# A change to a kernel

A Trainium2 kernel in raw Bass. Each change is traced through the code before it is run; then its result is given, and at the end why.

## The inputs

From the reference program:

~~~python
D_MODEL = 1024
BATCH = 1
SEQ = 512
DEPTH = 1
DEC_BATCH = 8
DEC_SEQ = 1
PAST_LEN = 4096
PAGE_SIZE = 128
MIX_DIM = D_MODEL
CONV_DIM = MIX_DIM // 2
CONV_GROUPS = 8
CONV_WIDTH = 3
RET_DIM = MIX_DIM - CONV_DIM
RET_HEADS = 4
RET_DK = RET_DIM // RET_HEADS
RET_DV = RET_DIM // RET_HEADS
RET_CHUNK = 128
ROPE_BASE = 10000.0
IN_PROJ_DIM = 3 * CONV_DIM + 4 * RET_DIM
N_GROUPS = 4
EXPERTS_PER_GROUP = 8
N_EXPERTS = N_GROUPS * EXPERTS_PER_GROUP
TOP_K_INNER = 2
D_FF_EXPERT = D_MODEL // 2
PLE_DIM = 256
EPS = 1e-6
kernel_name = 'hymba_conv_retention_hmoe_step'
_drawn_inputs = setup_inputs
def setup_inputs(seed: int = 0) -> dict:
    key = jax.random.key(seed)
    ks = jax.random.split(key, 24)
    nrm = jax.random.normal
    f32 = jnp.float32
    D = D_MODEL
    return {
        'x_prompt': nrm(ks[0], (BATCH, SEQ, D), f32),
        'x_sample': nrm(ks[1], (DEC_BATCH, DEC_SEQ, D), f32),
        'state_conv': nrm(ks[2], (DEPTH, DEC_BATCH, CONV_WIDTH - 1, CONV_DIM), f32),
        'state_ret': 0.5 * nrm(ks[3], (DEPTH, DEC_BATCH, RET_HEADS, RET_DK, RET_DV), f32),
        'p_prompt': nrm(ks[4], (DEPTH, BATCH, SEQ, PLE_DIM), f32),
        'p_sample': nrm(ks[5], (DEPTH, DEC_BATCH, DEC_SEQ, PLE_DIM), f32),
        'g_mix': 1.0 + 0.01 * nrm(ks[6], (DEPTH, D), f32),
        'w_in': nrm(ks[7], (DEPTH, D, IN_PROJ_DIM), f32) * D ** -0.5,
        'conv_w': nrm(ks[8], (DEPTH, CONV_WIDTH, CONV_DIM), f32) * CONV_WIDTH ** -0.5,
        'ret_gn': 1.0 + 0.01 * nrm(ks[9], (DEPTH, RET_DIM), f32),
        'w_o': nrm(ks[10], (DEPTH, MIX_DIM, D), f32) * MIX_DIM ** -0.5,
        'g_ffn': 1.0 + 0.01 * nrm(ks[11], (DEPTH, D), f32),
        'w_router_group': nrm(ks[12], (DEPTH, D, N_GROUPS), f32) * D ** -0.5,
        'b_router_group': 0.01 * nrm(ks[13], (DEPTH, N_GROUPS), f32),
        'w_router_expert': nrm(ks[14], (DEPTH, D, N_EXPERTS), f32) * D ** -0.5,
        'b_router_expert': 0.01 * nrm(ks[15], (DEPTH, N_GROUPS, EXPERTS_PER_GROUP), f32),
        'w_gate': nrm(ks[16], (DEPTH, N_EXPERTS, D, D_FF_EXPERT), f32) * D ** -0.5,
        'w_up': nrm(ks[17], (DEPTH, N_EXPERTS, D, D_FF_EXPERT), f32) * D ** -0.5,
        'w_down': nrm(ks[18], (DEPTH, N_EXPERTS, D_FF_EXPERT, D), f32) * D_FF_EXPERT ** -0.5,
        'g_ple': 1.0 + 0.01 * nrm(ks[19], (DEPTH, D), f32),
        'w_ple_proj': nrm(ks[20], (DEPTH, PLE_DIM, D), f32) * PLE_DIM ** -0.5,
        'w_ple_gate': nrm(ks[21], (DEPTH, D, D), f32) * D ** -0.5,
        'g_final': 1.0 + 0.01 * nrm(ks[22], (D,), f32),
    }
def setup_inputs(seed=0):
    import zlib
    import numpy as np
    out = dict(_drawn_inputs(seed))
    spreads = {}
    factors = {'ret_gn': 5.629,
     'g_ffn': 3.086,
     'b_router_group': 7.672,
     'b_router_expert': 4.426,
     'g_ple': 8.0,
     'g_final': 5.586}
    for name, (base, spread) in spreads.items():
        noise = np.random.default_rng([zlib.crc32(name.encode()), seed]).standard_normal(out[name].shape)
        drawn = base * np.exp(spread * noise) if base else spread * noise
        out[name] = __import__('jax').numpy.asarray(drawn.astype(out[name].dtype))
    for name, factor in factors.items():
        out[name] = (out[name] * factor).astype(out[name].dtype)
    return out
~~~

## The kernel

This version passes the check below. Parts that the changes do not touch are left out, as marked.

~~~python
from contextlib import ExitStack
import numpy as np
import concourse.bass as bass
from concourse import mybir
F32 = mybir.dt.float32
F32R = mybir.dt.float32r
F16 = mybir.dt.float16
I32 = mybir.dt.int32
ALU = mybir.AluOpType
ACT = mybir.ActivationFunctionType
AX = mybir.AxisListType
P = 128
D = 1024
KD = D // P
SEQ = 512
NB = 8
T = SEQ + NB
HALF = T // 2
TILES = [(t * P, min(P, T - t * P)) for t in range(5)]
NT = len(TILES)
PAST = 4096
H = 4
CC = 4
WIN_UNITS = 7
NG, EPG = 4, 8
NE = NG * EPG
NR = NG + NE
FF = 512
PLE = 256
EPS = 1e-6
ROWS = 64
OVER = 2 * T // ROWS
NTILE = NE + OVER
NOWHERE = 4096.0
RING = 6
UNIT = 4096
SCALE = float(P) ** -0.5
# ... lines 38 to 64 left out
READERS = dict(buf="D", x="D", q="AD", k="AD", v="A", vt="A", g="A", vb="D", so="D", ot="D", scA="D", scB="D", kt="D", pv="A",
               st="A", mn="DA", vr="AD", gc="A", hc="D", gb="D", co="A", wo="D", xt="A", rt="A", lg="D",
               pt="A", pp="A", rk="D", tot="D", ix="D", u="D", pa="A", pb="A", pg="A")
JOBS = job_list()
CHUNKS = [j for j in JOBS if j[0] in ("q", "k", "v", "g", "gc", "hc", "gb")]
UNIT_OF = dict(q=0, v=1, k=2, g=3, gc=4, hc=5, gb=6)
TAIL_TILES = [NT - 1] + list(range(NT - 1))
TAIL = [("u", 0), ("u", 1), ("pg", 0)]
for _n in range(1, NT):
    TAIL += [("pa", _n)] + ([("u", _n + 1)] if _n + 1 < NT else []) + [("pb", _n)]
GATES = [_job for _job in TAIL if _job[0] != "u"]
def gates(n):
    return sum(_job[1] < n for _job in GATES)
class Plan:
    def __init__(self, jobs):
        self.jobs = jobs
        self.at = {j: n for n, j in enumerate(jobs)}
    def pe(self, job):
        return self.at[job] + 1
    def count(self, engine, n):
        return sum(engine in READERS[k] for k, _ in self.jobs[:n + 1])
    def done(self, engine, job):
        return self.count(engine, self.at[job])
    def free(self, n):
        return (self.jobs[n - 4], READERS[self.jobs[n - 4][0]]) if n >= 4 else (None, "")
HEAD, REST = Plan(JOBS), Plan(TAIL)
WO_HIGH = {("hc", 2): (0,), ("gb", 2): (1,), ("hc", 3): (2, 3)}
HEAD_SLOT = [0, 1, 2, 3, 0, 1, 2, 3, 0]
FIRST_SLOTS, SECOND_SLOTS, PAIR_SLOTS = [4, 5, 1, 2, 3, 0], [None, None, 1, 4, 5, 0], [2, 3, 1, 4, 5, 0]
GATE_SLOTS = PAIR_SLOTS[0:2]
WO_PARTS = ((UNIT // 2, UNIT), (0, UNIT // 2))
WO_ORDER = [0, 4, 1, 2, 3]
def build(nc, a, o):
    y_rows = nc.dram_tensor("y_rows", [2 * T, D], F32, kind="Internal").ap()
    xn_rows = nc.dram_tensor("xn_rows", [T, D], F32, kind="Internal").ap()
# ... lines 100 to 102 left out
    with ExitStack() as ctx:
        def sb(name, shape, dt=F32):
            return ctx.enter_context(nc.sbuf_tensor(name, shape, dt))
        def sem(name):
            return ctx.enter_context(nc.semaphore(name))
        ps = ctx.enter_context(nc.psum_tensor("ps", [P, 8, 512], F32))
        psf = ps[:, :, :].rearrange("p b c -> p (b c)")
        def pair(n):
            return psf[:, (n % 4) * 1024:(n % 4) * 1024 + 1024]
        def halves(ap):
            return ap.rearrange("p (b c) -> p b c", b=2)[:, :, 0:HALF]
# ... lines 114 to 132 left out
        w_r = sb("w_r", [P, KD, NR])
        small = sb("small", [P, 256])
        stats = sb("stats", [P, 48])
        conv_hist = sb("conv_hist", [P, CC, NB, 2])
        new_z = sb("new_z", [P, CC, 10])
# ... lines 138 to 142 left out
        cuts = dict(gmix=8, gffn=8, gple=8, convw=12, gn=4, kdec=16, gam=4, bias=36, desc4=4, desc8=8, thr=8, live=5,
                    valp=10, half=1, nh2=1, eps=1, io48=NTILE)
        at, col = 0, {}
        for name, width in cuts.items():
            col[name] = small[:, at:at + width]
            at += width
        assert at <= 256
        uT = region_u[:, :].rearrange("p (k t) -> p k t", k=KD)
        def at_r(name, n, offset):
            return nc.alloc_sbuf_tensor_at(name, [P, n], F32R, offset=offset)
# ... lines 153 to 199 left out
        def scratch(n, dt=F32):
            words = n if dt == F32 else (n + 1) // 2
            ap = region_m[:, cursor[0]:cursor[0] + words]
            cursor[0] += words
            if dt != F32:
                ap = ap.bitcast(dt)
            return ap
# ... lines 207 to 242 left out
                  (region_m[:, spare_m:spare_m + 512], (2048, 2560)), (region_u[:, 3584:4096], (2560, 3072)),
                  (cos_t[:, 0:512], (3072, 3584)), (sin_t[:, 0:512], (3584, 4096))],
                 [(region_m[:, 0:512], (0, 512)), (region_z[:, 0:2048], (512, 2560)),
                  (region_v[:, 1024:2560], (2560, 4096))]]
        y_buf = [region_v[:, 0:2048], region_m[:, 0:2048]]
        u3T = [region_u[:, i * D:(i + 1) * D] for i in range(2)]
        gate = [region_u[:, 2 * D + i * D:3 * D + i * D] for i in range(2)]
        def gate_low(half, k):
            part, at = (gate_lo[0], k * 512) if half == 0 else (gate_lo_1[k // 4], k % 4 * 512)
            return part[:, at:at + 512]
        slot_filled = [sem(f"slot_filled{i}") for i in range(RING)]
        x_loaded = [sem(f"x_loaded{i}") for i in range(NT)]
        first_chunk = [sem(f"first_chunk{i}") for i in range(4)]
        pp_loaded = sem("pp_loaded")
        rope_loaded = sem("rope_loaded")
        w_hi_ready, w_lo_ready = sem("w_hi_ready"), sem("w_lo_ready")
        u_split = sem("u_split")
        consts_loaded = sem("consts_loaded")
        decay_loaded = sem("decay_loaded")
        state_loaded = [sem(f"state_loaded{i}") for i in range(4)]
        state_scaled = sem("state_scaled")
        state_stored = [sem(f"state_stored{i}") for i in range(4)]
        late_loaded, p_loaded = sem("late_loaded"), sem("p_loaded")
        wo_hi_ready, wo_lo_ready, ret_hi_ready, mix_split = (
            sem("wo_hi_ready"), [sem(f"wo_lo{i}_ready") for i in range(2)], sem("ret_hi_ready"), sem("mix_split"))
        route_loaded = sem("route_loaded")
        xn_stored = [sem(f"xn_stored{i}") for i in range(2)]
        misc_stored = sem("misc_stored")
        root_done = sem("root_done")
        rstd_done = sem("rstd_done")
        xs_done = sem("xs_done")
        act_step = sem("act_step")
        dve_step = sem("dve_step")
        pool_step = sem("pool_step")
        pool_turn, sp_turn = sem("pool_turn"), sem("sp_turn")
# ... lines 278 to 293 left out
        hy_done, hy_root, hy_rstd = sem("hy_done"), sem("hy_root"), sem("hy_rstd")
        gate_hi_ready, gate_lo_ready = sem("gate_hi_ready"), sem("gate_lo_ready")
        u3_ready, u3_hi_ready = sem("u3_ready"), sem("u3_hi_ready")
        pe_tail, act_tail, dve_tail = sem("pe_tail"), sem("act_tail"), sem("dve_tail")
        f_done, f_root, y_done, y_stored = sem("f_done"), sem("f_root"), sem("y_done"), sem("y_stored")
        def head_slot(n):
            return ring[:, HEAD_SLOT[n], :]
        def head_wait(eng, n):
            eng.wait_ge(slot_filled[HEAD_SLOT[n]], 16 * HEAD_SLOT[1:n + 1].count(HEAD_SLOT[n]))
        def chunk_of(n):
            kind, c = CHUNKS[n]
            return head_slot(UNIT_OF[kind])[:, c * D:(c + 1) * D]
        def pair_fill(i, j):
            slots = (FIRST_SLOTS, SECOND_SLOTS)[i] if isinstance(i, int) and i < 2 else PAIR_SLOTS
            slot = slots[j]
            fills = HEAD_SLOT[1:].count(slot) + 1 - int(slots is PAIR_SLOTS and slot in GATE_SLOTS)
            return slot, i * 16 + 16 * fills
        U_O = WIN_UNITS
        OVER_SLOTS = PAIR_SLOTS[2:5]
# ... lines 313 to 315 left out
        def _(sp):
            for t, (r0, m) in enumerate(TILES):
                sp.dma_start(xh[0:m, t, :], a["x"][r0:r0 + m, :]).then_inc(x_loaded[t], 16)
            for c in range(4):
                sp.dma_start(head_slot(0)[:, c * D:(c + 1) * D], a["w_in"][0, :, c * D:(c + 1) * D]).then_inc(
# ... lines 321 to 330 left out
            def load_first(*units):
                for j in units:
                    slot = FIRST_SLOTS[j]
                    sp.dma_start(ring[:, slot, :], a["w_exp"][j]).then_inc(slot_filled[slot], 16)
# ... lines 335 to 357 left out
            def load_pair(i):
                for j in range(6):
                    slot = PAIR_SLOTS[j]
                    if isinstance(i, int) and j < 2:
                        sp.wait_ge(gu_done, 2)
                    else:
                        sp.wait_ge(down_done if j % 3 == 2 else gu_done, i * 2 + (j // 3 - 1))
                    src = a["w_exp"][bass.ds(i * 6 + j, 1)].rearrange("a p c -> (a p) c")
                    sp.dma_start(ring[:, slot, :], src).then_inc(slot_filled[slot], 16)
# ... lines 367 to 402 left out
        def _(pool):
            def load_state(b):
                if b >= 4:
                    pool.wait_ge(state_stored[b % 4], 16 * (b // 4))
                    pool.wait_ge(pe_jobs, HEAD.pe(("so", 0)))
                pool.dma_start(state[b % 4].rearrange("p (h e) -> p h e", h=H), a["state_ret"][b].rearrange(
                    "h d e -> d h e")).then_inc(state_loaded[b % 4], 16)
            def low_half(n):
                pool.wait_ge(w_hi_ready, n + 1)
                if n >= 2:
                    pool.wait_ge(pe_jobs, HEAD.pe(CHUNKS[n - 2]))
                nc.gpsimd.tensor_tensor(w_lo[n % 2], chunk_of(n), w_hi[n % 2], ALU.subtract).then_inc(w_lo_ready, 1)
            gam = col["gam"].unsqueeze(2).to_broadcast([P, H, P])
            def scale_state(b):
                s3 = state[b % 4].rearrange("p (h e) -> p h e", h=H)
                pool.wait_ge(state_loaded[b % 4], 16 * (b // 4 + 1))
                nc.gpsimd.tensor_tensor(s3, s3, gam, ALU.mult).then_inc(state_scaled, 1)
            def store_state(b):
                pool.wait_ge(dve_jobs, HEAD.done("D", ("vb", b)))
                pool.dma_start(o["ret_s"][b].rearrange("h d e -> d h e"),
                               state[b % 4].rearrange("p (h e) -> p h e", h=H)).then_inc(state_stored[b % 4], 16)
            for n in range(len(CHUNKS)):
                low_half(n)
                if n < 4:
                    load_state(n)
                if n == 4:
                    pool.wait_ge(consts_loaded, 16 * 3)
                if 4 <= n < 8:
                    scale_state(n - 4)
                if n == 14:
                    for b in range(4):
                        store_state(b)
                if n == 15:
                    for b in range(4, NB):
                        load_state(b)
                    for b in range(4, NB):
                        scale_state(b)
                if n == 17:
                    for b in range(4, NB):
                        store_state(b)
            for q in range(2):
                at = slice(*WO_PARTS[q])
                pool.wait_ge(wo_hi_ready, 3 + q)
                nc.gpsimd.tensor_tensor(wo_lo[1][:, at], head_slot(U_O + 1)[:, at], wo_hi[1][:, at],
# ... lines 447 to 456 left out
            def store_rows(t):
                r0, m = TILES[t]
                n = WO_ORDER.index(t)
                pool.wait_ge(dve_jobs, HEAD.done("D", ("wo", t)))
                pool.dma_start(xn_rows[r0:r0 + m, :], xn[n % 2][0:m, :]).then_inc(xn_stored[n % 2], 16)
# ... lines 462 to 477 left out
            def copied(ins):
                steps[0] += 1
                ins.then_inc(pool_step, 1)
                pool.wait_ge(pool_step, steps[0])
            def start_gather(b, loaded):
                pool.sem_inc(pool_turn, 1)
                pool.indirect_dma_start(out=xg[b], out_offset=None, in_=xn_half,
                                        in_offset=bass.IndirectOffsetOnAxis(ap=gcol[:, b:b + 1], axis=0),
                                        bounds_check=2 * T - 1, oob_is_err=False).then_inc(loaded, 16)
            def start_scatter(b, stored):
                pool.sem_inc(pool_turn, 1)
                pool.indirect_dma_start(out=y_half, out_offset=bass.IndirectOffsetOnAxis(ap=scol[:, b:b + 1], axis=0),
                                        in_=out_sb[b], in_offset=None,
                                        bounds_check=4 * T - 1, oob_is_err=False).then_inc(stored, 16)
# ... lines 492 to 512 left out
            pair_of_experts(NE // 2 - 1, False)
            base = 2 * NE
            n_over = pool.value_load(over_expert[0:1, OVER:OVER + 1], min_val=0, max_val=OVER)
            with pool.If(n_over > 0):
                pool.wait_ge(out_stored[0], 16 * (NE // 2))
                pool.wait_ge(xg_loaded[0], 16 * (NE // 2))
                with pool.Fori(0, OVER) as q:
                    nc.gpsimd.tensor_copy(gcol[:, 0:1], index[:, bass.ds(q + NE, 1)]).then_inc(pool_step, 1)
                    nc.gpsimd.tensor_copy(scol[:, 0:1], index[:, bass.ds(q + NE + NTILE, 1)]).then_inc(pool_step, 1)
                    pool.wait_ge(pool_step, q * 2 + (base + 2))
                    start_gather(0, ov["xg"])
                    pool.wait_ge(ov["out"], q + 1)
                    start_scatter(0, ov["stored"])
                    pool.wait_ge(ov["stored"], q * 16 + 16)
            with pool.Else():
                pool.wait_ge(index_done, 1)
            for half, dst in enumerate((gate_lo[0][:, 2048:4096], gate_lo_1[1])):
                pool.wait_ge(gate_hi_ready, half * 2 + 2)
                nc.gpsimd.tensor_tensor(dst, ring[:, GATE_SLOTS[half], 2048:4096],
                                        gate_hi[half][:, 2048:4096], ALU.subtract).then_inc(gate_lo_ready, 1)
        @block.scalar
        def _(act):
            act.dma_start(small[:, 0:a["small"].shape[1]], a["small"]).then_inc(consts_loaded, 16)
            act.dma_start(ident[:, :], a["ident"]).then_inc(consts_loaded, 16)
            act.dma_start(buf_rows, a["state_conv"].rearrange("b r c -> (b r) c")).then_inc(consts_loaded, 16)
            steps = [0]
            def link(ins):
                steps[0] += 1
                ins.then_inc(act_step, 1)
                act.wait_ge(act_step, steps[0])
            eps = col["eps"]
            def high_half(n):
                if n < 4:
                    act.wait_ge(first_chunk[n], 16)
                else:
                    head_wait(act, UNIT_OF[CHUNKS[n][0]])
                if n >= 2:
                    act.wait_ge(pe_jobs, HEAD.pe(CHUNKS[n - 2]))
                    act.wait_ge(w_lo_ready, n - 1)
                nc.scalar.activation(w_hi[n % 2], chunk_of(n), ACT.Copy).then_inc(w_hi_ready, 1)
            def ffn_root(c):
                m, turn = TILES[c][1], WO_ORDER.index(c)
                act.wait_ge(h_done, turn + 1)
                if turn >= 2:
                    act.wait_ge(xn_stored[turn % 2], 16 * (turn // 2))
                link(nc.scalar.activation(xn[turn % 2][0:m, :], xh[0:m, c, :], ACT.Square,
                                          accum_out=stats[0:m, 15 + c:16 + c]))
                nc.scalar.activation(stats[0:m, 20 + c:21 + c], stats[0:m, 15 + c:16 + c], ACT.Sqrt,
                                     scale=1.0 / D, bias=eps[0:m, :]).then_inc(ffn_root_done, 1)
            for t, (r0, m) in enumerate(TILES):
                act.wait_ge(x_loaded[t], 16)
                if t == 0:
                    act.wait_ge(dve_step, 1)
                link(nc.scalar.activation(junk[0:m, :], xh[0:m, t, :], ACT.Square, accum_out=stats[0:m, t:t + 1]))
                if t == 0:
                    act.wait_ge(consts_loaded, 16 * 3)
                nc.scalar.activation(stats[0:m, 5 + t:6 + t], stats[0:m, t:t + 1], ACT.Sqrt, scale=1.0 / D,
                                     bias=eps[0:m, :]).then_inc(root_done, 1)
                act.wait_ge(rstd_done, t + 1)
                if t >= 2:
                    act.wait_ge(pe_jobs, HEAD.pe(("x", t - 2)))
                nc.scalar.activation(xs[t % 2][0:m, :], xh[0:m, t, :], ACT.Copy,
                                     scale=stats[0:m, 10 + t:11 + t]).then_inc(xs_done, 1)
                if t == 2:
                    high_half(0)
            act.dma_start(region_d[:, :], a["decay"]).then_inc(decay_loaded, 16)
            act.dma_start(meanw[:, :], a["meanw"]).then_inc(decay_loaded, 16)
            act.dma_start(w_r[:, :, :], a["w_r"]).then_inc(decay_loaded, 16)
            high_half(1)
            done = 0
            for n, (kind, c) in enumerate(JOBS):
                chunk = CHUNKS.index((kind, c)) if (kind, c) in CHUNKS else None
                if chunk is not None and chunk + 2 < len(CHUNKS):
                    high_half(chunk + 2)
                if (kind, c) in WO_HIGH:
                    for q in WO_HIGH[(kind, c)]:
                        half, at = q // 2, slice(*WO_PARTS[q % 2])
                        head_wait(act, U_O + half)
                        act.wait_ge(dve_jobs, HEAD.done("D", ("vr", H - 1)))
# ... lines 592 to 633 left out
                elif kind == "vr":
                    nc.scalar.activation(qk[:, H + c, :].rearrange("p (b c) -> p b c", b=2), halves(b), ACT.Sqrt,
                                         bias=eps).then_inc(act_jobs, 1)
                elif kind == "gc":
                    if c >= 2:
# ... lines 639 to 672 left out
            def evac_rows(b, count, t_done, out_sem):
                act.wait_ge(t_done, count)
                nc.scalar.activation(xgT[b], ps[:, b, :], ACT.Copy).then_inc(out_sem, 1)
            def silu(b, count, g_sem, out_sem):
                act.wait_ge(g_sem, count)
                nc.scalar.activation(sg[b], ps[:, 2 + b, 0:256], ACT.Silu).then_inc(out_sem, 1)
            def evac_out(b, count, d_sem, out_sem):
                act.wait_ge(d_sem, count)
                nc.scalar.activation(out_sb[b], ps[:, 6 + b, :], ACT.Copy).then_inc(out_sem, 1)
            def pair_of_experts(i, first, last):
                for b in range(2):
                    e = i * 2 + b
                    silu(b, e + 1, gu_done, silu_done)
                    if not (last and b == 1):
                        evac_rows(1 - b, e + 2, xt_done, xgT_ready)
                    if not first:
                        act.wait_ge(out_stored[b], i * 16)
                    evac_out(b, e + 1, down_done, out_ready)
            evac_rows(0, 1, xt_done, xgT_ready)
            pair_of_experts(0, True, False)
            with act.Fori(1, NE // 2 - 1) as i:
                pair_of_experts(i, False, False)
            pair_of_experts(NE // 2 - 1, False, True)
            n_over = act.value_load(over_expert[0:1, OVER:OVER + 1], min_val=0, max_val=OVER)
            with act.If(n_over > 0):
                act.wait_ge(out_stored[0], 16 * (NE // 2))
                with act.Fori(0, OVER) as q:
                    evac_rows(0, q + 1, ov["xt"], ov["xgT"])
                    silu(0, q + 1, ov["gu"], ov["silu"])
                    evac_out(0, q + 1, ov["down"], ov["out"])
            with act.Else():
                act.wait_ge(index_done, 1)
            act.wait_ge(out_ready, NE)
            act.wait_ge(down_done, NE)
            for q in range(4):
                half, at = q // 2, slice(q % 2 * 2048, q % 2 * 2048 + 2048)
                act.wait_ge(slot_filled[GATE_SLOTS[half]], pair_fill(NE // 2, half)[1])
                nc.scalar.activation(gate_hi[half][:, at], ring[:, GATE_SLOTS[half], at],
                                     ACT.Copy).then_inc(gate_hi_ready, 1)
            def high_rows(n):
                width = KD * TILES[TAIL_TILES[n]][1]
                act.wait_ge(u3_ready, n + 1)
                if n >= 2:
                    act.wait_ge(pe_tail, REST.pe(GATES[gates(n - 1) - 1]))
                nc.scalar.activation(u3_hi[n % 2][:, 0:width], u3T[n % 2][:, 0:width],
                                     ACT.Copy).then_inc(u3_hi_ready, 1)
            def gate_root(n):
                t = TAIL_TILES[n]
                m = TILES[t][1]
                act.wait_ge(hy_done, n + 1)
                link(nc.scalar.activation(gate[n % 2][0:m, :], xh[0:m, t, :], ACT.Square,
                                          accum_out=stats[0:m, 25 + t:26 + t]))
                nc.scalar.activation(stats[0:m, 30 + t:31 + t], stats[0:m, 25 + t:26 + t], ACT.Sqrt,
                                     scale=1.0 / D, bias=eps[0:m, :]).then_inc(hy_root, 1)
            def final_root(n):
                t = TAIL_TILES[n]
                m = TILES[t][1]
                act.wait_ge(f_done, gates(n + 1))
                link(nc.scalar.activation(gate[n % 2][0:m, :], xh[0:m, t, :], ACT.Square,
                                          accum_out=stats[0:m, t:t + 1]))
                nc.scalar.activation(stats[0:m, 5 + t:6 + t], stats[0:m, t:t + 1], ACT.Sqrt, scale=1.0 / D,
                                     bias=eps[0:m, :]).then_inc(f_root, 1)
            def sigmoid(kind, n):
                t, b, g = TAIL_TILES[n], pair(REST.at[(kind, n)]), gate[n % 2]
                m = TILES[t][1]
                act.wait_ge(pe_tail, REST.pe((kind, n)))
                act.wait_ge(hy_rstd, n + 1)
                if n >= 2 and kind != "pb":
                    act.wait_ge(f_done, gates(n - 1))
                rstd = stats[0:m, 35 + t:36 + t]
                if m == P:
                    at = slice(0, 512) if kind == "pa" else slice(512, D)
                    nc.scalar.activation(g[:, at], b[:, at], ACT.Sigmoid, scale=rstd).then_inc(act_tail, 1)
                else:
                    for c in range(4):
# ... lines 748 to 765 left out
        def _(dve):
            steps = [0]
            def link(ins):
                steps[0] += 1
                ins.then_inc(dve_step, 1)
                dve.wait_ge(dve_step, steps[0])
            V = nc.vector
            link(V.memset(stats[:, :], 1.0))
            def wide(ap, shape):
                return ap.unsqueeze(2).to_broadcast(shape)
            def first_largest(src, top, hot, table, shape):
                link(V.tensor_reduce(top, src, AX.X, ALU.max))
                link(V.tensor_tensor(hot, src, top.to_broadcast(shape), ALU.is_equal))
                link(V.tensor_tensor(hot, hot, table, ALU.mult))
                link(V.tensor_reduce(w1[1], hot, AX.X, ALU.max))
                link(V.tensor_tensor(hot, hot, w1[1].to_broadcast(shape), ALU.is_equal))
            shape4, shape8 = [P, NT, NG], [P, NT, EPG]
            hot_g, hot_1, hot_2, top_g, top_1, top_2 = w4[1], w8[1], w8[2], w1[5], w1[0], w1[2]
# ... lines 784 to 806 left out
            def of_choice(out, table):
                link(V.tensor_tensor(w64, pick, table, ALU.mult))
                link(V.tensor_reduce(out.rearrange("p (k t) -> p k t", k=2).unsqueeze(3), w64, AX.X, ALU.add))
# ... lines 810 to 853 left out
                                ALU.mult).then_inc(hot_done, 1)
            def route_experts(incl):
                link(V.tensor_tensor(ovx, incl[0:1, :].unsqueeze(1).to_broadcast([1, OVER, NE]),
                                     io16[0:1, :].unsqueeze(2).to_broadcast([1, OVER, NE]), ALU.is_le))
                link(V.tensor_reduce(ovc[:, 0:OVER].unsqueeze(2), ovx, AX.X, ALU.add))
                link(V.tensor_scalar(ovc[:, 0:OVER], ovc[:, 0:OVER], float(NE - 1), None, ALU.min))
                link(V.tensor_copy(ovc[:, OVER:OVER + 1], incl[0:1, NE - 1:NE]))
                link(V.tensor_copy(over_expert[:, :], ovc))
            def wo_low_half(q):
                at = slice(*WO_PARTS[q])
                dve.wait_ge(wo_hi_ready, q + 1)
                V.tensor_tensor(wo_lo[0][:, at], head_slot(U_O)[:, at], wo_hi[0][:, at],
                                ALU.subtract).then_inc(wo_lo_ready[0], 1)
            def x_rstd(t):
                m = TILES[t][1]
                dve.wait_ge(root_done, t + 1)
                V.reciprocal(stats[0:m, 10 + t:11 + t], stats[0:m, 5 + t:6 + t]).then_inc(rstd_done, 1)
            dve.wait_ge(consts_loaded, 16 * 3)
            x_rstd(0)
            x_rstd(1)
            done = 0
            for n, (kind, c) in enumerate(JOBS):
                if "D" not in READERS[kind]:
                    continue
                b = pair(n)
                if kind == "lg":
                    dve.wait_ge(pe_jobs, HEAD.pe(("wo", WO_ORDER[-1])))
                    link(V.memset(logit, 0.0))
                    link(V.memset(scan[0][:, 0:16], 0.0))
                    link(V.memset(scan[1][:, 0:16], 0.0))
                    dve.wait_ge(route_loaded, 16 * 4)
                dve.wait_ge(pe_jobs, n + 1)
                if done:
                    dve.wait_ge(dve_jobs, done)
                done += 1
                if kind == "buf":
                    V.tensor_copy(conv_hist[:, :, :, :].rearrange("p c b r -> p c (b r)"),
# ... lines 891 to 1001 left out
                elif kind == "gb":
# ... lines 1003 to 1005 left out
                    if c >= 2:
                        at = slice(0, 3 * T) if c == 2 else slice(3 * T, 4 * T)
                        ks = slice(0, 3) if c == 2 else slice(3, 4)
                        dve.wait_ge(dve_jobs, done)
                        link(V.tensor_copy(mix_few[:, ks, :], mixT[:, ks, SEQ:T]))
# ... lines 1011 to 1015 left out
                elif kind == "wo":
# ... lines 1017 to 1019 left out
                    else:
                        for g in range(4):
                            at = slice(g * 256, (g + 1) * 256)
                            ins = V.tensor_tensor(xh[0:m, c, at], xh[0:m, c, at], b[32 * g:32 * g + m, 0:256],
                                                  ALU.add)
                        ins.then_inc(h_done, 1)
                    dve.wait_ge(ffn_root_done, WO_ORDER.index(c) + 1)
                    link(V.reciprocal(stats[0:m, 10 + c:11 + c], stats[0:m, 20 + c:21 + c]))
                    turn = WO_ORDER.index(c)
                    if turn == 0:
# ... lines 1030 to 1032 left out
                    dve.wait_ge(h_done, turn + 1)
                    V.scalar_tensor_tensor(xn[turn % 2][0:m, :], xh[0:m, c, :], stats[0:m, 10 + c:11 + c],
                                           g_ffn_b[0:m, :], ALU.mult, ALU.mult).then_inc(dve_jobs, 1)
                elif kind == "lg":
                    bias = col["bias"].unsqueeze(1)
                    link(V.tensor_tensor(logit[:, 0:4, :], b[:, 0:4 * NR].rearrange("p (t c) -> p t c", t=4),
                                         wide(stats[:, 10:14], [P, 4, NR]), ALU.mult))
                    link(V.scalar_tensor_tensor(logit[0:NB, 4, :], b[0:NB, 512:512 + NR], stats[0:NB, 14:15],
                                                col["bias"][0:NB, :], ALU.mult, ALU.add))
                    V.tensor_tensor(logit[:, 0:4, :], logit[:, 0:4, :], bias.to_broadcast([P, 4, NR]),
# ... lines 1043 to 1054 left out
                elif kind == "ix":
                    at_x, at_y = slice(0, NTILE), slice(NTILE, 2 * NTILE)
                    V.tensor_copy(ixf[0][:, at_y], b[:, 0:NTILE]).then_inc(dve_jobs, 1)
                    dve.wait_ge(dve_jobs, done)
# ... lines 1059 to 1061 left out
                    link(V.tensor_scalar(ixf[0][:, at_x], index[:, at_y], 2.0, col["half"], ALU.mult, ALU.add))
# ... lines 1063 to 1066 left out
            def mult_up(b, count, s_sem, out_sem):
                dve.wait_ge(s_sem, count)
                V.tensor_tensor(hs[b], sg[b], ps[:, 2 + b, 256:512], ALU.mult).then_inc(out_sem, 1)
            def evac_h(b, count, t_sem, out_sem):
                dve.wait_ge(t_sem, count)
                V.tensor_copy(hT[b], ps[:, 4 + b, 0:256]).then_inc(out_sem, 1)
# ... lines 1073 to 1084 left out
            def combine(n, k):
                t = TAIL_TILES[n]
                m = TILES[t][1]
                yb, h = y_buf[n % 2], xh[0:m, t, :]
                if k == 0:
                    dve.wait_ge(y_loaded[n % 2], 16 * (n // 2 + 1))
                ins = V.scalar_tensor_tensor(h, yb[0:m, k * D:(k + 1) * D], wk[0:m, t, k:k + 1], h, ALU.mult, ALU.add)
                if k:
                    ins.then_inc(hy_done, 1)
                else:
                    link(ins)
# ... lines 1096 to 1117 left out
            def gate_rstd(n):
                t = TAIL_TILES[n]
                m = TILES[t][1]
                dve.wait_ge(hy_root, n + 1)
                V.reciprocal(stats[0:m, 35 + t:36 + t], stats[0:m, 30 + t:31 + t]).then_inc(hy_rstd, 1)
            def gated(kind, n):
                t = TAIL_TILES[n]
                m = TILES[t][1]
                g, x, h = gate[n % 2][0:m, :], pp[0:m, t, :], xh[0:m, t, :]
                at = dict(pa=slice(0, 512), pb=slice(512, D), pg=slice(0, D))[kind]
                dve.wait_ge(act_tail, GATES.index((kind, n)) + 1)
                dve.wait_ge(hy_done, n + 1)
                link(V.tensor_tensor(x[:, at], x[:, at], g[:, at], ALU.mult))
                V.tensor_tensor(h[:, at], h[:, at], x[:, at], ALU.add).then_inc(f_done, 1)
            def final_norm(n):
                t = TAIL_TILES[n]
                m = TILES[t][1]
                h = xh[0:m, t, :]
                dve.wait_ge(f_root, n + 1)
                link(V.reciprocal(stats[0:m, 10 + t:11 + t], stats[0:m, 5 + t:6 + t]))
                dve.wait_ge(f_done, gates(n + 1))
                V.scalar_tensor_tensor(h, h, stats[0:m, 10 + t:11 + t], g_fin_b[0:m, :], ALU.mult,
                                       ALU.mult).then_inc(y_done, 1)
            for half, dst in enumerate((gate_lo[0][:, 0:2048], gate_lo_1[0])):
                dve.wait_ge(gate_hi_ready, half * 2 + 1)
                V.tensor_tensor(dst, ring[:, GATE_SLOTS[half], 0:2048],
                                gate_hi[half][:, 0:2048], ALU.subtract).then_inc(gate_lo_ready, 1)
            combine(0, 0)
            combine(0, 1)
            split_rows(0)
            gate_rstd(0)
            for n in range(NT):
                if n + 1 < NT:
                    split_rows(n + 1)
                gated("pa" if n else "pg", n)
                if n:
                    final_norm(n - 1)
                if n + 1 < NT:
                    gate_rstd(n + 1)
                if n:
                    gated("pb", n)
            final_norm(NT - 1)
        @block.tensor
        def _(pe):
            mm, tr = nc.tensor.matmul, nc.tensor.transpose
            def over_tokens(out, w_of, src, ks, m=P):
                for half in range(2):
                    for k in range(ks):
                        last = mm(halves(out)[0:m, half, :], w_of(k), src(k, half * HALF), start=(k == 0), stop=(k == ks - 1))
                return last
            def over_tokens_split(out, n):
                wh, wl = (x[n % 2].rearrange("p (k c) -> p k c", k=KD) for x in (w_hi, w_lo))
                for half in range(2):
                    if n == 0 and half == 1:
                        pe.wait_ge(u_split, NT)
                    cols = slice(half * HALF, (half + 1) * HALF)
                    for k in range(KD):
                        for s, (w, u) in enumerate(((wh, u_hi), (wh, u_lo), (wl, u_hi))):
                            last = mm(halves(out)[:, half, :], w[:, k, :], u[:, k, cols],
                                      start=(k == 0 and s == 0), stop=(k == KD - 1 and s == 2))
                return last
            def few_rows(out, src, w_of, ks):
                for k in range(ks):
                    for g in range(4):
                        last = mm(out[32 * g:32 * g + NB, 0:256], src(k), w_of(k, g), start=(k == 0),
                                  stop=(k == ks - 1))
                return last
            def u_cols(k, c0):
                return uT[:, k, c0:c0 + HALF]
            pe.wait_ge(consts_loaded, 16 * 3)
            for n, (kind, c) in enumerate(JOBS):
                b = pair(n)
                prev, readers = HEAD.free(n)
                if "A" in readers:
                    pe.wait_ge(act_jobs, HEAD.done("A", prev))
                if prev and prev[0] == "wo":
                    pe.wait_ge(h_done, WO_ORDER.index(prev[1]) + 1)
                elif "D" in readers:
                    pe.wait_ge(dve_jobs, HEAD.done("D", prev))
                def after(engine, job):
                    pe.wait_ge(act_jobs if engine == "A" else dve_jobs, HEAD.done(engine, job))
                if kind == "buf":
                    for k in range(CC):
                        last = tr(b[:, 16 * k:16 * k + 16], buf_rows[:, k * P:(k + 1) * P], ident[0:16, 0:16])
                elif kind == "x":
                    m = TILES[c][1]
                    pe.wait_ge(xs_done, c + 1)
# ... lines 1205 to 1272 left out
                    def mix_hi(k):
                        src, at = (conv_hi, k * T) if k < CC else (ret_hi, (k - CC) * T)
                        return src[:, at + r0:at + r0 + m]
# ... lines 1276 to 1339 left out
            def rows_t(b, in_wait, out_sem):
                pe.wait_ge(*in_wait)
                for k in range(4):
                    last = tr(ps[:, b, k * P:(k + 1) * P], xg[b][:, k * P:(k + 1) * P], ident[:, :])
                last.then_inc(out_sem, 1)
            def in_ring(slot):
                return lambda k: ring[:, slot, k * 512:k * 512 + 512]
            def in_spare(i):
                def rows(k):
                    ap, (c0, _) = next(x for x in spare[i] if x[1][0] <= k * 512 < x[1][1])
                    return ap[:, k * 512 - c0:k * 512 - c0 + 512]
                return rows
            def gate_up(b, units, out_sem):
                xv = xgT[b].rearrange("p (k h r) -> p h k r", h=2, r=ROWS)
                for k in range(KD):
                    for side in range(2):
                        last = mm(ps[side * 64:side * 64 + 64, 2 + b, :], xv[:, k // 4, k % 4, :], units[side](k),
                                  start=(k == 0), stop=(k == KD - 1))
                last.then_inc(out_sem, 1)
            def hidden_t(b, out_sem):
                for k in range(2):
                    last = tr(ps[:, 4 + b, k * P:(k + 1) * P], hs[b][:, k * P:(k + 1) * P], ident[:, :])
                last.then_inc(out_sem, 1)
            def down(b, slot, out_sem):
                w = slot.rearrange("p (k c) -> p k c", k=4)
                for q in range(4):
                    side_in, k = divmod(q, 2)
                    hv = hT[b][:, k * P + side_in * 64:k * P + side_in * 64 + 64]
                    for side in range(2):
                        last = mm(ps[side * 64:side * 64 + 64, 6 + b, :], hv, w[:, q, side * 512:side * 512 + 512],
                                  start=(q == 0), stop=(q == 3))
                last.then_inc(out_sem, 1)
# ... lines 1372 to 1453 left out
def small_constants():
# ... lines 1455 to 1470 left out
    c = dict(
        kdec=kdec.reshape(P, 16), gam=np.tile(np.exp(lg.astype(np.float64)), (P, 1)),
        desc4=np.tile(np.arange(NG, 0, -1), (P, 1)), desc8=np.tile(np.arange(EPG, 0, -1), (P, 1)),
        thr=np.tile(np.arange(1, 9) * ROWS, (P, 1)),
        live=token > 0, valp=valp.reshape(P, 10), half=(np.arange(P) // 64).reshape(P, 1),
        nh2=(np.arange(P) // 64 - 2).reshape(P, 1), eps=np.full((P, 1), EPS), io48=np.tile(np.arange(NTILE), (P, 1)))
    c = {k: x.astype(np.float32) for k, x in c.items()}
    big = dict(
# ... lines 1479 to 1482 left out
        io128=np.tile(np.arange(P) % ROWS, (P, 1)).astype(np.float32),
        io32=np.tile(np.arange(NE), (P, 1)).astype(np.float32),
        io16=np.tile(np.arange(OVER), (P, 1)).astype(np.float32))
    return c, big
def columns(vector):
    return np.ascontiguousarray(vector.reshape(-1, P).T)
def k_major(w, width):
    k, n = w.shape
    return np.ascontiguousarray(w.reshape(k // P, P, n // width, width).transpose(2, 1, 0, 3).reshape(
        n // width, P, (k // P) * width))
def layout(i):
# ... lines 1494 to 1500 left out
    order = ["gmix", "gffn", "gple", "convw", "gn", "kdec", "gam", "bias", "desc4", "desc8", "thr", "live", "valp", "half", "nh2",
             "eps", "io48"]
    arrays["small"] = np.ascontiguousarray(np.concatenate([c[k] for k in order], 1))
    arrays["x"] = np.concatenate([g("x_prompt")[0], g("x_sample")[:, 0]], 0)
    arrays["p"] = np.concatenate([g("p_prompt")[0, 0], g("p_sample")[0, :, 0]], 0)
# ... lines 1506 to 1523 left out
OUTS = dict(y=(T, D), conv_p=(2, 512), ret_p=(H, P, P), conv_s=(NB, 2, 512), ret_s=(NB, H, P, P))
def kernel(**inputs):
# ... lines 1526 to 1529 left out
    ins = {k[3:]: nc.dram_tensor(k, v.shape, mybir.dt.from_np(v.dtype), kind="ExternalInput").ap()
           for k, v in arrays.items()}
    outs = {k: nc.dram_tensor(f"out_{k}", s, F32, kind="ExternalOutput").ap() for k, s in OUTS.items()}
# ... lines 1533 to 1539 left out
~~~

## The check

Each version is built for the chip and then run in the instruction-level simulator with its race detector on. The run must end, and the outputs must be finite and agree with the reference within bounds. A version can fail by a data race, a semaphore race, a deadlock, NaN or inf, wrong values, a read of memory that it has not written, or a refusal by the build. The simulator fills memory that was never written with NaN and refuses most reads of bytes that still belong to an earlier tile. The race detector takes semaphore waits and drains, with what follows from them, as order. Queue order serves between TensorE's matmuls and transposes, except in the row-tile case below; on another engine it does not order a compute instruction's write after an earlier compute instruction's read, whatever the distance. It also counts as data races, when nothing orders them, two engines on one PSUM bank and 32-partition quadrant, reads included; two matmuls from different row tiles of one tiling mode into one bank and quadrant; and two Pool instructions in which different Q7 cores both read or both write the same 16 partitions, the cores being counted from each operand's start partition. A wait on an engine's compute instruction covers its earlier compute instructions. Most reads of SBUF or PSUM bytes last written under another tensor's name are refused, padding included.

## Change 1, to the kernel above

~~~diff
--- before.py
+++ after.py
@@ -257,7 +257,7 @@
         rope_loaded = sem("rope_loaded")
         w_hi_ready, w_lo_ready = sem("w_hi_ready"), sem("w_lo_ready")
         u_split = sem("u_split")
-        consts_loaded = sem("consts_loaded")
+        small_loaded, consts_loaded = sem("small_loaded"), sem("consts_loaded")
         decay_loaded = sem("decay_loaded")
         state_loaded = [sem(f"state_loaded{i}") for i in range(4)]
         state_scaled = sem("state_scaled")
@@ -426,7 +426,7 @@
                 if n < 4:
                     load_state(n)
                 if n == 4:
-                    pool.wait_ge(consts_loaded, 16 * 3)
+                    pool.wait_ge(small_loaded, 16)
                 if 4 <= n < 8:
                     scale_state(n - 4)
                 if n == 14:
@@ -527,12 +527,12 @@
             with pool.Else():
                 pool.wait_ge(index_done, 1)
             for half, dst in enumerate((gate_lo[0][:, 2048:4096], gate_lo_1[1])):
-                pool.wait_ge(gate_hi_ready, half * 2 + 2)
+                pool.wait_ge(gate_hi_ready, half + 3)
                 nc.gpsimd.tensor_tensor(dst, ring[:, GATE_SLOTS[half], 2048:4096],
                                         gate_hi[half][:, 2048:4096], ALU.subtract).then_inc(gate_lo_ready, 1)
         @block.scalar
         def _(act):
-            act.dma_start(small[:, 0:a["small"].shape[1]], a["small"]).then_inc(consts_loaded, 16)
+            act.dma_start(small[:, 0:a["small"].shape[1]], a["small"]).then_inc(small_loaded, 16)
             act.dma_start(ident[:, :], a["ident"]).then_inc(consts_loaded, 16)
             act.dma_start(buf_rows, a["state_conv"].rearrange("b r c -> (b r) c")).then_inc(consts_loaded, 16)
             steps = [0]
@@ -560,12 +560,13 @@
                 nc.scalar.activation(stats[0:m, 20 + c:21 + c], stats[0:m, 15 + c:16 + c], ACT.Sqrt,
                                      scale=1.0 / D, bias=eps[0:m, :]).then_inc(ffn_root_done, 1)
             for t, (r0, m) in enumerate(TILES):
-                act.wait_ge(x_loaded[t], 16)
                 if t == 0:
                     act.wait_ge(dve_step, 1)
+                    link(nc.scalar.activation(stats[:, 40:41], stats[:, 41:42], ACT.Sqrt))
+                act.wait_ge(x_loaded[t], 16)
                 link(nc.scalar.activation(junk[0:m, :], xh[0:m, t, :], ACT.Square, accum_out=stats[0:m, t:t + 1]))
                 if t == 0:
-                    act.wait_ge(consts_loaded, 16 * 3)
+                    act.wait_ge(small_loaded, 16)
                 nc.scalar.activation(stats[0:m, 5 + t:6 + t], stats[0:m, t:t + 1], ACT.Sqrt, scale=1.0 / D,
                                      bias=eps[0:m, :]).then_inc(root_done, 1)
                 act.wait_ge(rstd_done, t + 1)
@@ -705,7 +706,7 @@
             act.wait_ge(out_ready, NE)
             act.wait_ge(down_done, NE)
             for q in range(4):
-                half, at = q // 2, slice(q % 2 * 2048, q % 2 * 2048 + 2048)
+                half, at = q % 2, slice(q // 2 * 2048, q // 2 * 2048 + 2048)
                 act.wait_ge(slot_filled[GATE_SLOTS[half]], pair_fill(NE // 2, half)[1])
                 nc.scalar.activation(gate_hi[half][:, at], ring[:, GATE_SLOTS[half], at],
                                      ACT.Copy).then_inc(gate_hi_ready, 1)
@@ -727,6 +728,8 @@
             def final_root(n):
                 t = TAIL_TILES[n]
                 m = TILES[t][1]
+                if n == NT - 1:
+                    link(nc.scalar.activation(stats[:, 40:41], eps, ACT.Sqrt))
                 act.wait_ge(f_done, gates(n + 1))
                 link(nc.scalar.activation(gate[n % 2][0:m, :], xh[0:m, t, :], ACT.Square,
                                           accum_out=stats[0:m, t:t + 1]))
@@ -868,8 +871,8 @@
                 m = TILES[t][1]
                 dve.wait_ge(root_done, t + 1)
                 V.reciprocal(stats[0:m, 10 + t:11 + t], stats[0:m, 5 + t:6 + t]).then_inc(rstd_done, 1)
-            dve.wait_ge(consts_loaded, 16 * 3)
             x_rstd(0)
+            dve.wait_ge(small_loaded, 16)
             x_rstd(1)
             done = 0
             for n, (kind, c) in enumerate(JOBS):
@@ -1139,7 +1142,7 @@
                 V.scalar_tensor_tensor(h, h, stats[0:m, 10 + t:11 + t], g_fin_b[0:m, :], ALU.mult,
                                        ALU.mult).then_inc(y_done, 1)
             for half, dst in enumerate((gate_lo[0][:, 0:2048], gate_lo_1[0])):
-                dve.wait_ge(gate_hi_ready, half * 2 + 1)
+                dve.wait_ge(gate_hi_ready, half + 1)
                 V.tensor_tensor(dst, ring[:, GATE_SLOTS[half], 0:2048],
                                 gate_hi[half][:, 0:2048], ALU.subtract).then_inc(gate_lo_ready, 1)
             combine(0, 0)
@@ -1184,7 +1187,7 @@
                 return last
             def u_cols(k, c0):
                 return uT[:, k, c0:c0 + HALF]
-            pe.wait_ge(consts_loaded, 16 * 3)
+            pe.wait_ge(consts_loaded, 16 * 2)
             for n, (kind, c) in enumerate(JOBS):
                 b = pair(n)
                 prev, readers = HEAD.free(n)
~~~

### Trace

1. Hunks in order.
 - a: new semaphore `small_loaded` beside `consts_loaded`.
 - b: Pool at `n == 4` waits `small_loaded` 16 instead of `consts_loaded` 48.
 - c: Pool's gate low halves wait `gate_hi_ready` at `half + 3`.
 - d: the `small` DMA increments `small_loaded`.
 - e: ACT at t = 0 adds a `Sqrt` from `stats[:, 41:42]` to `stats[:, 40:41]`, moves the `x_loaded` wait after it, and waits `small_loaded` before `eps`.
 - f: ACT's `q` loop goes half-minor: `half = q % 2`, `at` from `q // 2`.
 - g: `final_root(NT - 1)` adds a `Sqrt` of `eps` into `stats[:, 40:41]`.
 - h: DVE runs `x_rstd(0)` first, then waits `small_loaded`.
 - i: DVE's gate low halves wait at `half + 1`.
 - j: PE waits `consts_loaded` 32.

2. Semaphore totals for a, d, j. After the change, `consts_loaded` receives 16 from `ident` and 16 from `buf_rows`, total 32. PE waits 32, which only both DMAs together can meet. `small_loaded` receives 16 from one DMA, and ACT, DVE and Pool wait 16. The Trainium skill's DMA page says only the full count means the data landed; both waits ask for the full count of every DMA that shares the semaphore. Does a wait for 48 remain? The printed waits on 48 stood in Pool, ACT, DVE and PE, and all four are altered. No printed wait asks for 48 any more, so no hang comes from these.

3. Which engine reads what the split no longer covers? PE's `buf` job reads `buf_rows` and `ident[0:16, 0:16]`, both under the 32. The printed PE code reads nothing of `small`. ACT's first read of `small` is `bias=eps[0:m, :]` at t = 0, directly after `act.wait_ge(small_loaded, 16)`. Pool's first read is `gam` in `scale_state(0)` at n = 4, after its wait; at n = 0..3 Pool only runs `low_half` and state loads, neither touching `small`. DVE's `x_rstd(0)` touches only `stats`; the wait follows, before `x_rstd(1)` and the job loop that uses `bias`, `half` and the others.

4. Do ACT, DVE or Pool rely on the other two DMAs being done? A printed use is DVE's `buf` copy, which reads PSUM after `pe_jobs` reaches 1. PE had waited for both DMAs, so that chain carries their completion. Any write over the bytes of `buf_rows` must already be ordered behind PE's transposes reading them, and that same order puts it behind the DMA. Nothing printed on the other three engines reads `ident`.

5. The early `Sqrt`. ACT waits `dve_step` 1, the completion of `link(V.memset(stats[:, :], 1.0))`. That memset writes all 48 columns on 128 partitions, so column 41 holds 1.0 and column 40 is written before being overwritten. Input and output are both [128, 1] F32 in SBUF, legal on ScalarE. Can another DVE link supply the 1? The DVE link waits after each increment, and the memset is the first, so value 1 means the memset. sqrt(1.0) = 1.0 is finite. Does the extra `link` shift a constant? `steps[0]` goes to 1 here and the `Square` takes 2; the count is kept by the list, and printed `act_step` waits come only from `link`.

6. Moved `x_loaded` wait. For t = 0 it follows the new `Sqrt` and precedes the `Square` reading `xh[0:m, 0, :]`. For t = 1..4 the wait is still first and before the same read. Closed.

7. Column 40 against its neighbours. Printed `stats` columns are t, 5+t, 10+t, 15+t, 20+t, 25+t, 30+t and 35+t with t up to 4, so the highest is 39. Column 40 belongs to no printed job. At the start DVE's concurrent writes are in column 10 (`x_rstd(0)`), which waits `root_done` anyway.

8. The circular risk at start. ACT at t = 0: `Sqrt`, `Square`, wait `small_loaded`, `Sqrt` with `root_done` = 1, then wait `rstd_done` 1. DVE: wait `root_done` 1, reciprocal, then wait `small_loaded`. The DMA issues stand ahead of all this on ACT's own queue, so `small_loaded` is not blocked by any wait. `x_rstd(1)` is reached after it. No cycle.

9. Gate high halves, by hand. q = 0: half 0, columns 0:2048, count 1. q = 1: half 1, 0:2048, count 2. q = 2: half 0, 2048:4096, count 3. q = 3: half 1, 2048:4096, count 4. All four quarters are covered once. DVE: half 0 needs `gate_hi[0][:, 0:2048]`, waits 1, matches q = 0; half 1 needs `gate_hi[1][:, 0:2048]`, waits 2, matches q = 1. Pool: half 0 needs `[:, 2048:4096]`, waits 3, matches q = 2; half 1 waits 4, matches q = 3. ScalarE is the only incrementer, and the PSUM page of the Trainium skill describes its queue as strict FIFO, so the counts name the quarters in order.

10. The ring reads. DVE at half 1 reads `ring[:, GATE_SLOTS[1], 0:2048]` and now waits only 2. Is the slot full? q = 1 first waits `slot_filled[GATE_SLOTS[1]]` at `pair_fill(NE // 2, 1)[1]`, so count 2 carries it. Pool at half 0 is covered through q = 0. The earlier write of `gate_hi[1]` at q = 1 and of `gate_lo_1[0]` by DVE: what frees those bytes? ACT stands behind `out_ready` NE, `down_done` NE and the overflow branch before q = 0, and behind slot 1's fill before q = 1. That is every condition the old q = 2 had, apart from the old q = 1 copy, which touches `gate_hi[0]` and slot 0 only.

11. PE's wait on `gate_lo_ready` lies in lines left out. From the printed part, the first gate job in `TAIL` is `("pg", 0)`, and `few_rows` runs k outside and all four column groups inside. A count of 4 covers the same set as before. The number of increments stays four on `gate_hi_ready` and on `gate_lo_ready`.

12. The late `Sqrt` in g. For n = 4 the input `eps` is [128, 1] from `small`, filled on all rows by `np.full((P, 1), EPS)`, and landed long before. Its output overwrites column 40, last written by the same engine under a `link` with its own wait, so the two writes are ordered. sqrt(1e-6) is finite. The `link` waits on its own increment only, so it can close no cycle with `f_done`.

13. Weighing: no data value that reaches an output changes, and every renumbered wait matches the quarter it names. The riskiest new access is DVE's read of `gate_hi[1][:, 0:2048]` at count 2, closed by `half, at = q % 2, ...` putting that quarter second, behind its own `slot_filled` wait. What remains is the unseen PE wait on the gate halves and unseen uses of `consts_loaded` or column 40. The forecast is a pass.

Verdict before the run: it passes the check (chance of passing: 90 in 100).

### Result

The version passed the check.

## Why change 1 passed

A near version deadlocked:

~~~text
DeadlockException: Deadlock detected!
simulate(): machine quiescent with 42 timeline(s) still parked — deadlock:
  core 0 I-1257: parked on SemWait { wait: SyncWait { sync_type: semaphore, id: 151, ant_name: Some("pe_jobs"), wait_mode: sem_ge_imm, wait_value: Some(1), wait_reg: None }, receive_overhead_ns: 7 }
  core 0 I-2106: parked on SemWait { wait: SyncWait { sync_type: semaphore, id: 121, ant_name: Some("consts_loaded"), wait_mode: sem_ge_imm, wait_value: Some(48), wait_reg: None }, receive_overhead_ns: 29 }
~~~

From that version to this one:

~~~diff
--- before.py
+++ after.py
@@ -872,7 +872,6 @@
                 dve.wait_ge(root_done, t + 1)
                 V.reciprocal(stats[0:m, 10 + t:11 + t], stats[0:m, 5 + t:6 + t]).then_inc(rstd_done, 1)
+            x_rstd(0)
             dve.wait_ge(small_loaded, 16)
-            dve.wait_ge(consts_loaded, 16 * 2)
-            x_rstd(0)
             x_rstd(1)
             done = 0
@@ -1189,5 +1188,5 @@
             def u_cols(k, c0):
                 return uT[:, k, c0:c0 + HALF]
-            pe.wait_ge(consts_loaded, 16 * 3)
+            pe.wait_ge(consts_loaded, 16 * 2)
             for n, (kind, c) in enumerate(JOBS):
                 b = pair(n)
~~~

The split most easily breaks at the counts. After the change `small` increments `small_loaded`, and only the `ident` and `buf_rows` DMAs increment `consts_loaded`, so its total is 2 × 16 = 32. The rule, from the code: a wait value must not exceed what the increments supply. `pe.wait_ge(consts_loaded, 16 * 2)` asks for exactly 32, which both DMAs together must reach.

The near version kept `pe.wait_ge(consts_loaded, 16 * 3)`. Its message shows I-2106 parked on `consts_loaded` at 48, a value 32 never meets. That wait stands before PE's job loop, so `pe_jobs` stays at 0. I-1257, parked on `pe_jobs` at 1, is likely DVE at its first job; the message does not name the engine. In the kernel before the change the same 48 was met, because `small` still supplied the third 16.

The other risks close too. ACT, DVE and Pool wait for `small_loaded` 16 before their first printed use of `small`. The early `Sqrt` reads column 41 after the memset of `stats`. The gate order of quarters gives counts 1 and 2 for the low columns and 3 and 4 for the high ones, matching `half + 1` and `half + 3`.

On a chip. No chip run of this version is shown, and a pass in the simulator leaves that open.

The trace in hindsight. The forecast was right. Step 2 decided it: two DMAs give 32, PE waits 32, and all four printed waits on 48 are altered. That is the place where the near version hung. Steps 3, 5, 8 and 9 close the moved reads and the gate counts, and their numbers recount correctly. Step 4 rests on left-out lines for any write over the bytes of `buf_rows`, and step 11 for PE's waits on the gate halves. The passing run settles both doubts for the simulator, as well as any unseen wait on `consts_loaded` that would have hung.

To carry over. When one DMA of several is moved from a shared semaphore to its own, recount the increments left on the old one and check the value of every wait on it, on each engine. Then check that each engine reading the moved data first waits on the new semaphore, itself or through a chain of waits.
